# A change to a kernel

A Trainium2 kernel in raw Bass. Each change is traced through the code before it is run; then its result is given, and at the end why.

## The inputs

From the reference program:

~~~python
D_MODEL = 1024
BATCH = 1
SEQ = 512
DEPTH = 4
DEC_BATCH = 8
DEC_SEQ = 8
PAST_LEN = 1024
PAGE_SIZE = 128
N_MIXERS = 3
N_GMLP_LAYERS = (DEPTH + 2) // 3
N_CONV_LAYERS = (DEPTH + 1) // 3
N_MLA_LAYERS = DEPTH // 3
ALPHA = (2.0 * DEPTH) ** 0.25
BETA = (8.0 * DEPTH) ** -0.25
LN_EPS = 1e-5
RMS_EPS = 1e-6
GMLP_DIM = 2 * D_MODEL
GMLP_GROUPS = 8
GMLP_CHUNK = 128
CONV_WIDTH = 31
MLA_HEADS = 8
MLA_Q_RANK = 384
MLA_KV_RANK = 256
MLA_NOPE = 128
MLA_ROPE = 64
MLA_V = 128
ROPE_THETA = 10000.0
Q_BLOCK = 128
MLA_SCALE = (MLA_NOPE + MLA_ROPE) ** -0.5
FFN_DIM = ((8 * D_MODEL + 3 * 256 - 1) // (3 * 256)) * 256
kernel_name = 'hybrid_gmlp_conformer_mla_adaln_deepnorm_step'
~~~

The reference program's inputs, by name, type and shape:

~~~text
x_prompt: float32 [1, 512, 1024]
x_sample: float32 [8, 8, 1024]
cache_ckv: float32 [1, 80, 128, 256]
cache_krope: float32 [1, 80, 128, 64]
state_conv: float32 [1, 8, 30, 1024]
page_table: int32 [8, 8]
c_prompt: float32 [1, 1024]
c_sample: float32 [8, 1024]
ada_w: float32 [4, 1024, 6144]
ada_b: float32 [4, 6144]
ln_mix_g: float32 [4, 1024]
ln_mix_b: float32 [4, 1024]
ln_ffn_g: float32 [4, 1024]
ln_ffn_b: float32 [4, 1024]
ffn_w_gate: float32 [4, 1024, 2816]
ffn_w_up: float32 [4, 1024, 2816]
ffn_w_down: float32 [4, 2816, 1024]
gmlp_w_in: float32 [2, 1024, 4096]
gmlp_ln_g: float32 [2, 2048]
gmlp_ln_b: float32 [2, 2048]
gmlp_w_s: float32 [2, 8, 128, 128]
gmlp_b_s: float32 [2, 8, 128]
gmlp_w_out: float32 [2, 2048, 1024]
conv_w_pw1: float32 [1, 1024, 2048]
conv_b_pw1: float32 [1, 2048]
conv_w_dw: float32 [1, 31, 1024]
conv_b_dw: float32 [1, 1024]
conv_ln_g: float32 [1, 1024]
conv_ln_b: float32 [1, 1024]
conv_w_pw2: float32 [1, 1024, 1024]
conv_b_pw2: float32 [1, 1024]
mla_w_down: float32 [1, 1024, 704]
mla_g_q: float32 [1, 384]
mla_g_kv: float32 [1, 256]
mla_w_uq: float32 [1, 384, 1536]
mla_w_uk: float32 [1, 256, 8, 128]
mla_w_uv: float32 [1, 256, 8, 128]
mla_w_o: float32 [1, 1024, 1024]
~~~

## The kernel

This version passes the check below. Parts that the changes do not touch are left out, as marked.

~~~python
from contextlib import ExitStack
import numpy as np
import concourse.bass as bass
from concourse import mybir
F32 = mybir.dt.float32
F32R = mybir.dt.float32r
I32 = mybir.dt.int32
ACT = mybir.ActivationFunctionType
ALU = mybir.AluOpType
AX = mybir.AxisListType
P = 128
D = 1024
KT = D // P
SEQ = 512
DEC_B, DEC_T = 8, 8
NS = DEC_B * DEC_T
TOK = SEQ + NS
HALF = TOK // 2
HP = SEQ - HALF
TT = 5
DEPTH = 4
NC = 1 + DEC_B
ADA_M = 6 * KT
FFN = 2816
GDIM = 2048
GROUPS = 8
# ... lines 27 to 39 left out
UNIT = 1024
SLOTS, BANKS = 5, 4
# ... lines 42 to 50 left out
RING_T = 4
# ... lines 52 to 57 left out
    def up(self, k=1):
        self.n += k
        return self.n
# ... lines 61 to 64 left out
def half_cols(h):
    return slice(h * HALF, (h + 1) * HALF)
def trunk(nc, A, O):
    ctx = ExitStack()
    with ctx:
        def sem(name):
            return ctx.enter_context(nc.semaphore(name))
        top = [-(-nc.sbuf_base // 64) * 64]
        def at(name, shape, dt, offset):
            return nc.alloc_sbuf_tensor_at(name, shape, dt, offset=offset)
        def size(shape):
            n = 4
            for s in shape[1:]:
                n *= s
            return -(-n // 64) * 64
        def sb(name, shape, dt=F32):
            t = at(name, shape, dt, top[0])
            top[0] += size(shape)
            return t
        def region(nbytes):
            start = top[0]
            top[0] += nbytes
            return start
        class Place:
            def __init__(self, start, nbytes, tag):
                self.at, self.end, self.tag = start, start + nbytes, tag
            def __call__(self, name, shape, dt=F32):
                t = at(name, shape, dt, self.at)
                self.at += size(shape)
                assert self.at <= self.end, (self.tag, name, self.at - self.end)
                return t
        ident = sb("ident", [P, P])
        ones = sb("ones", [P, P])
        xa = sb("xa", [P, KT, TOK])
        par = sb("par", [P, C_END])
        cs = sb("cs", [P, RING_T, KT, NC])
        cb = sb("cb", [P, RING_T, KT, NC])
        ag = sb("ag", [P, 2 * DEPTH + 1, KT])
        ab = sb("ab", [P, 2 * DEPTH + 1, KT])
# ... lines 104 to 112 stand in the diff
        w_lo = sb("w_lo", [P, SLOTS, UNIT], F32R)
        w_raw = at("w_raw", [P, SLOTS, UNIT], F32, top[0] - size([P, SLOTS, UNIT]))
        HB = 2 * KT * TOK * 4
        h_at = region(HB)
        h_hi = at("h_hi", [P, KT, TOK], F32R, h_at)
        h_lo = at("h_lo", [P, KT, TOK], F32R, h_at + HB // 2)
        a_at = region(HB)
        a_hi = at("a_hi", [P, KT, TOK], F32R, a_at)
        a_lo = at("a_lo", [P, KT, TOK], F32R, a_at + HB // 2)
        LNB = 4 * TOK * 8
        ln_at = region(LNB)
# ... lines 124 to 134 left out
        sq = at("sq", [P, KT, TOK], F32, h_at + HB // 2)
        s_at = top[0]
        SB = nc.sbuf_usable_end - s_at
        HFB = 2 * 4 * HALF * 4
        hf_at = s_at + (SB - HFB) // 64 * 64
        hf = at("hf", [P, 2, 4, HALF], F32, hf_at)
        sp0 = Place(s_at, SB, "setup")
        x_in = sp0("x_in", [P, TT, D])
        stage = sp0("stage", [P, 4, P])
        sp1 = Place(s_at, SB, "gmlp")
        v_sb = sp1("v_sb", [P, TT, GDIM])
        wsT = sp1("wsT", [P, GROUPS, P])
# ... lines 147 to 155 stand in the diff
        ws_raw = ga("ws_raw", [P, GROUPS, P])
        wss_raw = ga("wss_raw", [NS, GROUPS, P])
        tril = ga("tril", [P, P])
        ada_w0 = ga("ada_w0", [P, ADA0, 2048])
        bst = ga("bst", [P, TT, GROUPS, 6])
        sp2 = Place(s_at, SB, "conv")
        full = sp2("full", [P, 2, FULL])
        yc = sp2("yc", [P, KT, TOK])
        stT = sp2("stT", [P, KT, DEC_B * CTX])
        snew = sp2("snew", [P, 2, NS])
        wdT = sp2("wdT", [P, KT, CW])
        st = sp2("st", [NS + CTX, D])
# ... lines 168 to 224 left out
        pb = ctx.enter_context(nc.psum_tensor("pb", [P, 8, 512], F32))
# ... lines 226 to 234 left out
        acc_ready = sem("acc_ready")
        acc_free = sem("acc_free")
        aux_ready = sem("aux_ready")
        aux_free = sem("aux_free")
# ... lines 239 to 248 left out
        a_ready = sem("a_ready")
# ... lines 250 to 255 left out
        yc_ready = sem("yc_ready")
        var_ready = sem("var_ready")
        std_ready = sem("std_ready")
        sg_ready = sem("sg_ready")
        v_ready = sem("v_ready")
        ws_in = sem("ws_in")
# ... lines 262 to 267 stand in the diff
        full_ready = sem("full_ready")
        wd_ready = sem("wd_ready")
        diag_free = sem("diag_free")
        diag_ready = sem("diag_ready")
        st_ready = sem("st_ready")
        d_ready = sem("d_ready")
# ... lines 274 to 294 left out
        def one(t, m, cols=slice(None)):
            return t[:, m, cols]
        def per_row(t, e, m):
            r = t[:, e % RING_T, m, :]
            return r[:, 0:1], r[:, 1:NC].unsqueeze(2).to_broadcast([P, DEC_B, DEC_T])
        def bt(ap):
            return ap.rearrange("p (b t) -> p b t", b=DEC_B)
# ... lines 302 to 322 left out
        plan = Plan()
# ... lines 324 to 327 left out
        def plan_down_norm(w, k0, kt, by_half=False):
# ... lines 329 to 434 left out
        def _(sp):
# ... lines 436 to 445 left out
            for name in ("conv_b_pw1", "conv_b_dw", "conv_ln_g", "conv_ln_b", "conv_b_pw2", "c_prompt", "c_sample"):
                src = A[name].rearrange("l (m c) -> (l m) c", c=P)
# ... lines 448 to 451 left out
            for dst, src in loads:
                sp.dma_start(dst, src).then_inc(const_in, 16)
            U = Tally()
            def load_to(end):
                while U.n < end:
                    u = U.n
                    s = u % SLOTS
                    if u >= SLOTS:
                        sp.wait_ge(acc_ready, plan.freed[u - SLOTS])
                    at_ = 0
                    for src in plan.srcs[u]:
                        words = src.shape[1] * src.shape[2]
                        sp.dma_start(w_raw[:, s, at_:at_ + words].rearrange("p (k n) -> p k n", k=src.shape[1]), src
                                     ).then_inc(raw_full[s], 16)
                        at_ += words
                    U.up()
# ... lines 468 to 478 left out
            def ffn(l):
# ... lines 480 to 491 left out
                load_to(plan.mark[l, "end"])
            ada_to(0, KT)
            a_n = Tally()
            for l in range(DEPTH):
                j, t = l // 3, 2 * l
                if l % 3 == 0:
                    for gg in range(GROUPS):
                        load_to(plan.mark[l, "v", gg])
                        if l == 0:
                            ada_to(0, KT + sum(ADA_V[:gg]) + ADA0)
                    sp.wait_ge(h_ready, 4 * t + 4)
                    for ph in range(2):
                        for g in range(4 * ph, 4 * ph + 4):
                            load_to(plan.mark[l, ph, 2 * (g % 4)])
                            sp.wait_ge(a_ready, 8 + a_n.n - 4)
                            for n, name in enumerate(("gmlp_ln_g", "gmlp_ln_b")):
                                sp.dma_start(gbt[:, g % 2, n, :], A[name][j, g * 256:(g + 1) * 256]
                                             .partition_broadcast(P)).then_inc(gb_full[g % 2], 16)
                            sp.dma_start(bsb[:, g % 2, :], A["gmlp_b_s"][j, g:g + 1, :]
                                         .broadcast_to([P, P])).then_inc(gb_full[g % 2], 16)
                            a_n.up(4)
                elif l % 3 == 1:
                    a_n.up(16)
                else:
                    load_to(plan.mark[l, "q"])
# ... lines 517 to 535 left out
                    sp.wait_ge(nm_ready, 4 * HEADS + DEC_B // 2)
# ... lines 537 to 549 left out
            for n in range(2):
                sp.wait_ge(vo_done[n], VOUTS * 16 + 16)
            sp.wait_ge(kv_out, 64)
        @block.gpsimd
        def _(pool):
            DG = Tally()
            def split_to(end):
                while U.n < end:
# ... lines 558 to 562 left out
                    nc.gpsimd.tensor_tensor(w_lo[:, s, 0:w], w_raw[:, s, 0:w], w_hi[:, s, 0:w].bitcast(F32),
                                            ALU.subtract).then_inc(split_full, 1)
                    U.up()
            U = Tally()
# ... lines 567 to 607 left out
        def _(pe):
            pe.sem_inc(diag_free, 2)
            U, G, X, AR, PR, AT, AB = [Tally() for _ in range(7)]
            def take_units(k):
                pe.wait_ge(split_full, U.n + k)
                slots = [(U.n + n) % SLOTS for n in range(k)]
                U.up(k)
                return slots
            def mm(out, lhsT, rhs, start, stop):
                return nc.tensor.matmul(out, lhsT, rhs, start=start, stop=stop)
# ... lines 618 to 639 left out
            def acc_bank():
                pe.wait_ge(acc_free, G.n + 1)
                return G.n % BANKS
            def aux_bank():
                pe.wait_ge(aux_free, X.n + 1)
                return BANKS + X.n % BANKS
            def product(out, ks, w_at, m_hi, m_lo, w_moves=False):
                n = len(ks)
                for q, k in enumerate(ks):
                    s, cols = w_at(k)
# ... lines 650 to 655 left out
            def half_product(slot, kt, h, act, waits=None, a_waits=None):
                b = acc_bank()
                hi, lo = act
                if waits is not None or a_waits is not None:
                    for k in range(kt):
                        if k % 4 == 0 and a_waits is None:
                            pe.wait_ge(h_ready, 4 * waits + 2 * h + k // 4 + 1)
                        elif k % 4 == 0:
                            pe.wait_ge(a_ready, 8 + a_waits + 8 * h + k + 4)
                        for e, (w, a) in enumerate(((w_hi, hi), (w_hi, lo), (w_lo, hi))):
                            last = mm(pb[:, b, 0:HALF], w[:, slot, k * P:(k + 1) * P], a[:, k, half_cols(h)],
                                      k == 0 and e == 0, k == kt - 1 and e == 2)
                else:
                    last = product(pb[:, b, 0:HALF], range(kt), lambda k: (slot, slice(k * P, (k + 1) * P)),
                                   lambda k: hi[:, k, half_cols(h)], lambda k: lo[:, k, half_cols(h)])
                last.then_inc(acc_ready, 1)
                G.up()
            def transposes(parts):
                b = aux_bank()
                for n, (c0, src) in enumerate(parts):
                    rows, cols = src.shape
# ... lines 677 to 686 stand in the diff
            def two_banks(t, h):
                banks = []
                for _ in range(2):
                    banks.append(aux_bank())
                    X.up()
                stat_banks[t, h] = banks
                return [pb[:, b, 0:HALF] for b in banks]
            def second_stats():
                mean_p, sq_p = two_banks(NT.n, 1)
                cols = half_cols(1)
# ... lines 697 to 700 left out
                mm(mean_p, ones[:], part[:, 0, 1, cols], False, True).then_inc(mean_ready, 1)
                mm(sq_p, ones[:], part[:, 1, 1, cols], False, True).then_inc(aux_ready, 1)
# ... lines 703 to 706 left out
            def first_four(t, h, step, units=None):
                for part_ in range(2):
                    pe.wait_ge(h_ready, 4 * t + 2 * h + part_ + 1)
                    for i in range(4):
                        if part_ == 0:
                            if units is not None and i % 2 == 0:
                                units(i // 2)
                            pe.wait_ge(acc_free, G.n + i + 1)
                        for k in range(4 * part_, 4 * part_ + 4):
                            last = step(i, k, (G.n + i) % BANKS)
                        if part_:
                            last.then_inc(acc_ready, 1)
# ... lines 719 to 741 left out
            def conv_stats(h):
                mean_p, sq_p = two_banks("conv", h)
                cols = half_cols(h)
# ... lines 745 to 751 left out
            def down_norm(kt, turn=False, by_half=False):
                slots = []
                for m in range(4):
                    slots += take_units(1)
                    if by_half:
                        half_product(slots[m], kt, 0, (a_hi, a_lo), a_waits=AR.n - 16)
                        continue
                    for h in range(2):
                        pe.wait_ge(a_ready, 8 + AR.n - 1 + h)
                        half_product(slots[m], kt, h, (a_hi, a_lo))
                    if turn and m == 1:
                        ada_turn()
                if by_half:
                    for s in slots:
                        half_product(s, kt, 1, (a_hi, a_lo), a_waits=AR.n - 16)
                slots = []
                for m in range(4):
                    slots += take_units(1)
                    half_product(slots[m], kt, 0, (a_hi, a_lo))
                mean_p, sq_p = two_banks(NT.n, 0)
                cols = half_cols(0)
                pe.wait_ge(part_ready, PT.n + 1)
                mm(mean_p, ones[:], part[:, 0, 0, cols], True, False)
                mm(sq_p, ones[:], part[:, 1, 0, cols], True, False)
                b = acc_bank()
                for k in range(kt):
                    for e, (w, a) in enumerate(((w_hi, a_hi), (w_hi, a_lo), (w_lo, a_hi))):
                        last = mm(pb[:, b, 0:HALF], w[:, slots[0], k * P:(k + 1) * P], a[:, k, half_cols(1)],
                                  k == 0 and e == 0, k == kt - 1 and e == 2)
                    if k == kt // 2 - 1:
                        pe.wait_ge(part_ready, PT.n + 3)
                        mm(mean_p, ones[:], part[:, 0, 1, cols], False, False)
                        pe.wait_ge(y_ready, YR.n + 4)
                        mm(mean_p, ones[:], xa[:, 7, cols], False, True).then_inc(mean_ready, 1)
                        mm(sq_p, ones[:], part[:, 1, 1, cols], False, False)
                        pe.wait_ge(sq_ready, SQ.n + 4)
                        mm(sq_p, ones[:], sq[:, 7, cols], False, True).then_inc(aux_ready, 1)
                last.then_inc(acc_ready, 1)
                G.up()
                for m in range(1, 4):
                    half_product(slots[m], kt, 1, (a_hi, a_lo))
            def gate_up(first, count, wait_h, fresh, more):
# ... lines 794 to 798 left out
                for m in range(2 * fresh, count):
                    s_a, s_b = take_units(2)
                    for h in range(2):
                        for s in (s_a, s_b):
                            half_product(s, KT, h, (h_hi, h_lo))
# ... lines 804 to 806 left out
            for n, rows in enumerate((P, DEPTH * ADA_M - P, P, C_END - C_PW1)):
                transposes([(0, stage[0:rows, n, :])])
            for tt in range(TT):
                rows = P if tt < 4 else NS
                for q in range(2):
                    transposes([(i * P, x_in[0:rows, tt, (4 * q + i) * P:(4 * q + i + 1) * P]) for i in range(4)])
# ... lines 813 to 818 stand in the diff
                for h in range(2):
                    first_tokens(t, h, slots, (256, 256))
                for n, (gg, tt) in enumerate(first_order(GROUPS)):
                    if n < 8:
                        if l == 0 and (gg, tt) == (0, TT - 1):
                            ada_pairs(ADA_V[0])
                        continue
                    if gg not in slots:
                        slots[gg] = take_units(2)
                    b = acc_bank()
                    product(pb[:, b, 0:256], range(KT),
                            lambda k: (slots[gg][k // 4], slice(k % 4 * 256, k % 4 * 256 + 256)),
                            lambda k: h_hi[:, k, token_tile(tt)], lambda k: h_lo[:, k, token_tile(tt)],
                            w_moves=True).then_inc(acc_ready, 1)
# ... lines 833 to 866 stand in the diff
                t = 2 * l
                def state_turns():
                    pe.wait_ge(st_in_full, 48)
                    transposes([(k * CW, wd_in[:, k * P:(k + 1) * P]) for k in range(KT)])
                    for k in range(KT):
                        transposes([(n * 4 * CTX, st_in[:, n, k * P:(k + 1) * P]) for n in range(2)])
# ... lines 873 to 876 left out
                for m in range(KT):
# ... lines 878 to 888 left out
                    last.then_inc(aux_ready, 1)
# ... lines 890 to 897 left out
            def tok_major(chunk, tt, kts, hi, lo):
                slots, slot_of, n = chunk
                b = acc_bank()
                product(pb[:, b, 0:n], range(kts),
                        lambda k: (slots[slot_of(k)[0]], slice(slot_of(k)[1] * n, (slot_of(k)[1] + 1) * n)),
                        lambda k: hi[:, k, token_tile(tt)], lambda k: lo[:, k, token_tile(tt)],
                        w_moves=True).then_inc(acc_ready, 1)
                G.up()
            def mla(l):
# ... lines 907 to 921 left out
                for k in range(6):
                    def src(tt):
# ... lines 924 to 1081 left out
            for tt in range(TT):
                pe.wait_ge(xa_ready, 16 * 2 * DEPTH + (8 if tt < 2 else 16))
                cols = slice(tt * P, min((tt + 1) * P, TOK))
# ... lines 1085 to 1092 left out
        def _(act):
            fn = nc.scalar.activation
            G, Q, SV, VNA, KA = Tally(), Tally(), Tally(), Tally(), Tally()
# ... lines 1096 to 1103 left out
            def down_norm():
                square(0, 4, 0)
                square(0, 4, 1)
                square(4, 7, 0)
                square(7, 8, 0)
                G.up(16)
# ... lines 1110 to 1115 left out
            def apply(t, early, loads=None):
                for h in range(2):
# ... lines 1118 to 1122 left out
                    for g in range(2):
# ... lines 1124 to 1126 left out
                        for i in range(4):
# ... lines 1128 to 1130 left out
                            for dst in (hf[:, g, i, 0:w], h_hi[:, m, h * HALF:h * HALF + w]):
                                last = fn(dst, xa[:, m, h * HALF:h * HALF + w], ACT.Identity,
                                          scale=cs[:, t % RING_T, m, 0:1], bias=cb[:, t % RING_T, m, 0:1])
# ... lines 1134 to 1140 left out
            def residuals(t):
                act.wait_ge(h_ready, 4 * (t + 1))
                for h in range(2):
                    for m in range(KT):
                        fn(xa[:, m, half_cols(h)], xa[:, m, half_cols(h)], ACT.Identity,
                           scale=ag[:, t, m:m + 1], bias=ab[:, t, m:m + 1]).then_inc(xa_ready, 1)
            def final():
                t = 2 * DEPTH
                for h in range(2):
                    deviation(t, h)
                    for m in range(KT):
                        if m % 2 == 0:
                            act.wait_ge(n_ready, 8 * t + 4 * h + m // 2 + 1)
                        fn(xa[:, m, half_cols(h)], xa[:, m, half_cols(h)], ACT.Identity,
                           scale=ag[:, t, m:m + 1], bias=ab[:, t, m:m + 1]).then_inc(xa_ready, 1)
                    if h == 0:
                        square(4, 8, 1)
            def gate(q, b, func, **kw):
                act.wait_ge(acc_free, G.n - 2 + BANKS)
                act.wait_ge(acc_ready, G.n + 1)
                fn(sg[:, q, :], pb[:, b, 0:HALF], func, **kw).then_inc(sg_ready, 1)
# ... lines 1162 to 1173 left out
            def conv_gate(m, q):
                act.wait_ge(acc_free, G.n - 2 + BANKS)
                act.wait_ge(acc_ready, G.n + 2)
                fn(sg[:, q, :], pb[:, (G.n + 1) % BANKS, 0:HALF], ACT.Sigmoid, bias=one1(par, m, C_PW1 + KT)
                   ).then_inc(sg_ready, 1)
                G.up(2)
            def gmlp_v(gg, tt):
                act.wait_ge(acc_ready, G.n + 1)
                fn(v_sb[:, tt, gg * 256:(gg + 1) * 256], pb[:, G.n % BANKS, 0:256], ACT.Gelu).then_inc(v_ready, 1)
# ... lines 1183 to 1186 left out
            def gmlp(l):
                j, ws = l // 3, A["gmlp_w_s"][l // 3]
                act.wait_ge(ws_zero, j + 1)
                act.dma_start(ws_raw[:], ws.rearrange("g t s -> t g s")).then_inc(ws_in, 16)
                act.dma_start(tril[:], A["c_tril"]).then_inc(ws_in, 16)
                for b in range(DEC_B):
                    act.dma_start(wss_raw[8 * b:8 * b + 8, :, NS + 8 * b:NS + 8 * b + 8],
                                  ws[:, 0:8, 0:8].rearrange("g t s -> t g s")).then_inc(ws_in, 16)
                for n, (gg, tt) in enumerate(first_order(GROUPS)):
                    if n == 10:
                        residuals(2 * l)
                    if n >= 4:
# ... lines 1199 to 1220 stand in the diff
                for n in range(2):
                    act.dma_start(st_in[:, n, :], st[n * 4 * CTX:(n + 1) * 4 * CTX]).then_inc(st_in_full, 16)
                act.dma_start(wd_in[:], A["conv_w_dw"][0]).then_inc(st_in_full, 16)
                act.dma_start(O["new_conv_sample"][0, :, 0:CTX - DEC_T, :],
                              A["state_conv"][0, :, DEC_T:, :]).then_inc(out_done, 16)
            def conv_first():
                for m in range(2):
                    conv_gate(m, m)
            def conv(l):
                conv_first()
                residuals(2 * l)
                for m in range(KT):
# ... lines 1233 to 1235 left out
                    fn(sqy[:, m % 2, :], yc[:, m, :], ACT.Square).then_inc(ysq_ready, 1)
# ... lines 1237 to 1240 left out
                act.dma_start(O["new_conv_prompt"][0, 0], st_p).then_inc(out_done, 16)
                act.dma_start(O["new_conv_sample"][0, :, CTX - DEC_T:, :], st_s).then_inc(out_done, 16)
                for h in range(2):
                    deviation("conv", h)
                for h in range(2):
                    for g in range(2):
                        n = 2 * h + g
                        act.wait_ge(yn_ready, n + 1)
                        if n >= 2:
                            act.wait_ge(a_ready, KA.n + 8 + 4 * (n - 1))
                        for i in range(4):
                            m = 4 * g + i
                            last = fn(hf[:, g, i, :], yc[:, m, half_cols(h)], ACT.Silu,
                                      scale=par[:, C_CG + m:C_CG + m + 1], bias=par[:, C_CB + m:C_CB + m + 1])
# ... lines 1255 to 1265 left out
            def mla(l):
# ... lines 1267 to 1306 left out
                for p in range(DEC_B // 2):
                    act.wait_ge(nm_ready, NA + p + 1)
                    for q in range(3):
                        k0, k1 = (q * 512, (q + 1) * 512) if q < 2 else (PAST, PAST + P)
                        fn(sp_[:, k0:k1], pb[:, score_banks[p][q], 0:k1 - k0], ACT.Exp, scale=SCALE,
                           bias=satt[:, 0:1], accum_out=satt[:, 1 + q:2 + q])
# ... lines 1313 to 1334 left out
        def _(dve):
            v = nc.vector
            G, X, XR, SG = Tally(), Tally(), Tally(), Tally()
            ST, SQ, GB = Tally(), Tally(), [Tally(), Tally()]
            def aux():
                dve.wait_ge(aux_ready, XR.up())
                b = BANKS + X.n % BANKS
                X.up()
                return b
            def split(hi, lo, src):
                v.tensor_copy(hi, src)
                dve.drain()
                return v.tensor_tensor(lo, src, hi.bitcast(F32), ALU.subtract)
# ... lines 1348 to 1371 left out
            AG, AC, PR = Tally(), Tally(), Tally()
# ... lines 1373 to 1377 left out
            def ada_coefs(l, g):
                def add(dst, e):
# ... lines 1380 to 1384 left out
                def scaled(t):
                    n = t % 2
                    tr = t % RING_T
                    if t:
                        gain, bias = [ln_rows(2 * (1 - n) + e, l - 1 + n).unsqueeze(2).to_broadcast([P, KT, NC])
# ... lines 1390 to 1422 left out
            SQ, HF = Tally(), Tally()
            def add_norm(e, m, h):
                gp, gs = per_row(gate, e, m)
                dve.wait_ge(acc_ready, G.n + 1)
                ps = pb[:, G.n % BANKS, 0:HALF]
                w = HP if h else HALF
                y = one(xa, m, slice(h * HALF, h * HALF + w))
                if h:
                    v.tensor_tensor(bt(ps[:, HP:HALF]), bt(ps[:, HP:HALF]), gs, ALU.mult)
                last_ = v.scalar_tensor_tensor(out=y, in0=ps[:, 0:w], scalar=gp, in1=y, op0=ALU.mult, op1=ALU.add)
                if h:
                    dve.drain()
                    ys = one(xa, m, slice(SEQ, TOK))
                    last_ = v.tensor_tensor(ys, ys, ps[:, HP:HALF], ALU.add)
                last_.then_inc(acc_free, 1)
                G.up()
# ... lines 1439 to 1476 left out
            def halves(h, g):
# ... lines 1478 to 1482 left out
                v.tensor_tensor(h_lo[:, ms, half_cols(h)], hf[:, g], h_hi[:, ms, half_cols(h)].bitcast(F32),
                                ALU.subtract).then_inc(h_ready, 1)
            def down_norm(e, early=None, turn=False, by_half=False):
# ... lines 1486 to 1529 left out
                second.invert()
                for g in range(2):
                    for m0 in (4 * g, 4 * g + 2):
                        second.normalise(m0, m0 + 2)
                    if not last:
                        samples(t, g)
                        if g == 0:
# ... lines 1537 to 1564 stand in the diff
                v.tensor_tensor(pr[:, q, :], pb[:, (G.n + 1) % BANKS, 0:HALF], sg[:, q, :], ALU.mult
                                ).then_inc(acc_free, 2)
                G.up(2)
            def gated_split(m, h, q):
                dve.drain()
                split(one(a_hi, m, half_cols(h)), one(a_lo, m, half_cols(h)), pr[:, q, :]).then_inc(a_ready, 1)
            def gated(m, h, q):
                gated_product(h, q)
                gated_split(m, h, q)
            def ffn_first():
# ... lines 1575 to 1588 left out
            def gmlp_v(gg, tt):
                dve.wait_ge(v_ready, VV.up())
                v.bn_stats(bst[:, tt, gg, :], v_sb[:, tt, gg * 256:(gg + 1) * 256]).then_inc(acc_free, 1)
                G.up()
            def gmlp_first():
                for n in range(4):
                    gmlp_v(n // 2, n % 2)
            def gmlp(l):
                j = l // 3
                v.memset(wss_raw[:], 0.0).then_inc(ws_zero, 1)
                for n, (gg, tt) in enumerate(first_order(GROUPS)):
                    if n >= 4:
# ... lines 1601 to 1670 stand in the diff
                dve.wait_ge(acc_ready, G.n + 2)
                dve.wait_ge(sg_ready, SG.up())
                ps = pb[:, G.n % BANKS, 0:HALF]
                w = HALF if h == 0 else HP
                if h:
                    v.scalar_tensor_tensor(out=snew[:, m % 2, :], in0=ps[:, HP:HALF], scalar=b1,
                                           in1=sg[:, q, HP:HALF], op0=ALU.add, op1=ALU.mult)
                v.scalar_tensor_tensor(out=full[:, m % 2, CTX + h * HALF:CTX + h * HALF + w],
                                       in0=ps[:, 0:w], scalar=b1, in1=sg[:, q, 0:w],
                                       op0=ALU.add, op1=ALU.mult).then_inc(acc_free, 2)
# ... lines 1681 to 1684 left out
            def conv(l):
# ... lines 1686 to 1688 left out
                v.tensor_copy(wdT[:].rearrange("p k w -> p (k w)"), pb[:, aux(), 0:KT * CW]).then_inc(aux_free, 1)
                for m in range(KT):
                    v.tensor_copy(stT[:, m, :], pb[:, aux(), 0:DEC_B * CTX]).then_inc(aux_free, 1)
# ... lines 1692 to 1701 left out
                def taps(m):
                    yp, ys = one(yc, m, slice(0, SEQ)), bt(one(yc, m, slice(SEQ, TOK)))
# ... lines 1704 to 1715 left out
                    v.reduce_sum(ys, prods[m % 2][:], AX.X).then_inc(prod_used, 1)
                    v.scalar_tensor_tensor(out=yp, in0=pb[:, aux(), :], scalar=bd, in1=yp, op0=ALU.add, op1=ALU.add)
                    dve.drain().then_inc(aux_free, 2)
# ... lines 1719 to 1721 left out
                    for dst, n, c0 in ((st_p, CTX, 0), (st_s, NS, P)):
                        last_ = v.tensor_copy(dst[:, m * P:(m + 1) * P], pb[0:n, b, c0:c0 + P])
                    last_.then_inc(aux_free, 1)
# ... lines 1725 to 1757 left out
            def mla(l):
# ... lines 1759 to 1790 left out
                for k in range(6):
                    for n, (cols, src) in enumerate(((slice(0, SEQ), slice(0, SEQ)), (slice(SEQ, TOK), slice(NS, P)))):
                        ps = pb[:, aux(), src]
# ... lines 1794 to 1825 left out
                def evac_absorbed(h):
                    for c in range(2):
                        for hf_ in range(2):
                            dve.wait_ge(acc_ready, G.n + 1)
                            ps = pb[:, G.n % BANKS, 0:HALF]
# ... lines 1831 to 2006 left out
def kernel(**inputs):
# ... lines 2008 to 2011 left out
    feeds, A, O = {}, {}, {}
    for name, a in arrays.items():
        feeds["in_" + name] = a
        A[name] = nc.dram_tensor("in_" + name, a.shape, mybir.dt.from_np(a.dtype), kind="ExternalInput").ap()
    for name, shape in OUTS_.items():
        O[name] = nc.dram_tensor("out_" + name, shape, F32, kind="ExternalOutput").ap()
# ... lines 2018 to 2020 left out
~~~

## The check

Each version is built for the chip and then run in the instruction-level simulator with its race detector on. The run must end, and the outputs must be finite and agree with the reference within bounds. A version can fail by a data race, a semaphore race, a deadlock, NaN or inf, wrong values, a read of memory that it has not written, or a refusal by the build. The simulator fills memory that was never written with NaN and refuses most reads of bytes that still belong to an earlier tile.

## Change 1, to the kernel above

~~~diff
--- before.py
+++ after.py
@@ -104,9 +104,9 @@
         gate = sb("gate", [P, RING_T, KT, NC])
         cact = sb("cact", [P, KT, CP])
         mtmp = sb("mtmp", [P, KT, NC])
-        ada_row = sb("ada_row", [P, 512])
+        ada_row_at = region(size([P, TOK]))
+        ada_row = at("ada_row", [P, 512], F32, ada_row_at)
         epsl = sb("epsl", [P, 2])
-        smt = sb("smt", [P, NS])
         pt_sb = sb("pt_sb", [1, DEC_B * PAGES], I32)
         w_hi_at = top[0]
         w_hi = sb("w_hi", [P, SLOTS, UNIT], F32R)
@@ -147,9 +147,10 @@
         wssT = sp1("wssT", [P, GROUPS, NS])
         bag = sp1("bag", [P, TT, 2])
         vrs = sp1("vrs", [P, TT])
+        vnb = sp1("vnb", [P, TT])
         gl = Place(ln_at, LNB, "gmlp-ln")
         vn = gl("vn", [P, 2, TT, 256])
-        u_sb = gl("u_sb", [P, TOK])
+        u_sb = (gl("u_sb0", [P, TOK]), at("u_sb1", [P, TOK], F32, ada_row_at))
         gbt = gl("gbt", [P, 2, 2, 256])
         bsb = gl("bsb", [P, 2, P])
         ga = Place(a_at, HB, "gmlp-act")
@@ -262,6 +263,8 @@
         ws_zero = sem("ws_zero")
         ws_ready = sem("ws_ready")
         gb_full = [sem(f"gb_full{i}") for i in range(2)]
+        vr_ready = sem("vr_ready")
+        vh_ready = sem("vh_ready")
         vn_ready = sem("vn_ready")
         vo_done = [sem(f"vo_done{i}") for i in range(2)]
         st_in_full = sem("st_in_full")
@@ -677,10 +680,21 @@
                     last = nc.tensor.transpose(pb[0:cols, b, c0:c0 + rows], src, ident[0:rows, 0:rows])
                 last.then_inc(aux_ready, 1)
                 X.up()
-            def down(kt):
+            def down(kt, late=0):
                 for m in range(KT):
                     (s,) = take_units(1)
                     for h in range(2):
+                        if m == 0 and h == 0 and late:
+                            b = acc_bank()
+                            for k in range(kt):
+                                if k in (0, kt - late):
+                                    pe.wait_ge(a_ready, 8 + AR.n - 2 * (late if k == 0 else 0))
+                                for e, (w, a) in enumerate(((w_hi, a_hi), (w_hi, a_lo), (w_lo, a_hi))):
+                                    last = mm(pb[:, b, 0:HALF], w[:, s, k * P:(k + 1) * P], a[:, k, 0:HALF],
+                                              k == 0 and e == 0, k == kt - 1 and e == 2)
+                            last.then_inc(acc_ready, 1)
+                            G.up()
+                            continue
                         pe.wait_ge(a_ready, 8 + AR.n - 1 + h)
                         half_product(s, kt, h, (a_hi, a_lo))
             PT, YR, SQ, NT = Tally(), Tally(), Tally(), Tally(1)
@@ -813,6 +827,11 @@
             pe.wait_ge(act_c, 1)
             ada_pairs(KT)
             ada_turn()
+            def spatial_turns(l):
+                pe.wait_ge(ws_ready, l // 3 + 1)
+                for q in range(2):
+                    transposes([(i * P, ws_raw[:, 4 * q + i, :]) for i in range(4)])
+                transposes([(g * NS, wss_raw[:, g, :]) for g in range(GROUPS)])
             def gmlp(l):
                 t = 2 * l
                 slots = {}
@@ -833,34 +852,37 @@
                     G.up()
                     if l == 0 and tt == TT - 1:
                         ada_pairs(ADA_V[gg])
-                pe.wait_ge(ws_ready, l // 3 + 1)
-                for q in range(2):
-                    transposes([(i * P, ws_raw[:, 4 * q + i, :]) for i in range(4)])
-                transposes([(g * NS, wss_raw[:, g, :]) for g in range(GROUPS)])
+                    if (gg, tt) == (3, TT - 1):
+                        spatial_turns(l)
                 if l == 0:
                     ada_turn()
+                def gated_u(i):
+                    (s,) = take_units(1)
+                    for h in range(2):
+                        half_product(s, KT, h, (h_hi, h_lo))
+                def spatial(i):
+                    g, mt = divmod(i, 2)
+                    pe.wait_ge(vn_ready, VN.n + g + 1)
+                    b = aux_bank()
+                    for tt in range(4):
+                        last = mm(pb[:, b, tt * P:(tt + 1) * P], vn[:, g % 2, tt, mt * P:(mt + 1) * P],
+                                  one(wsT, g), True, True)
+                    last.then_inc(aux_ready, 1)
+                    X.up()
+                    b = aux_bank()
+                    mm(pb[:, b, 0:NS], vn[:, g % 2, 4, mt * P:(mt + 1) * P], one(wssT, g),
+                       True, True).then_inc(aux_ready, 1)
+                    X.up()
                 for ph in range(2):
-                    for g in range(4 * ph, 4 * ph + 4):
-                        gg = g % 2
-                        VN.up()
-                        for mt in range(2):
-                            (s,) = take_units(1)
-                            for h in range(2):
-                                half_product(s, KT, h, (h_hi, h_lo))
-                            pe.wait_ge(vn_ready, VN.n)
-                            b = aux_bank()
-                            for tt in range(4):
-                                last = mm(pb[:, b, tt * P:(tt + 1) * P], vn[:, gg, tt, mt * P:(mt + 1) * P],
-                                          one(wsT, g), True, True)
-                            last.then_inc(aux_ready, 1)
-                            X.up()
-                            b = aux_bank()
-                            mm(pb[:, b, 0:NS], vn[:, gg, 4, mt * P:(mt + 1) * P], one(wssT, g),
-                               True, True).then_inc(aux_ready, 1)
-                            X.up()
+                    gated_u(8 * ph)
+                    for i in range(8 * ph, 8 * ph + 8):
+                        if i % 8 < 7:
+                            gated_u(i + 1)
+                        spatial(i)
                     AR.up(16)
                     if ph == 0:
-                        down(KT)
+                        down(KT, late=2)
+                VN.up(GROUPS)
                 down_norm(KT)
             VN = Tally()
             def conv(l):
@@ -1199,22 +1221,38 @@
                         gmlp_v(gg, tt)
                 act.wait_ge(var_ready, SV.up())
                 fn(vrs[:], bag[:, :, 1], ACT.Sqrt, bias=epsl[:, 0:1]).then_inc(std_ready, 1)
-                for ph in range(2):
-                    for g in range(4 * ph, 4 * ph + 4):
-                        gg = g % 2
-                        act.wait_ge(vn_ready, VNA.up())
-                        act.dma_start(O["new_gmlp_v_sample"][l // 3].rearrange("b t c -> (b t) c")
-                                      [:, g * 256:(g + 1) * 256], vn[NS:P, gg, 4, :]).then_inc(vo_done[gg], 16)
-                        for mt in range(2):
-                            for h in range(2):
-                                act.wait_ge(acc_ready, G.n + 1)
-                                act.wait_ge(a_ready, KA.n + 7)
-                                fn(u_sb[:, half_cols(h)], pb[:, G.n % BANKS, 0:HALF], ACT.Gelu
-                                   ).then_inc(sg_ready, 1)
-                                G.up()
-                                KA.up()
-                    if ph == 0:
+                def normalise_v(g):
+                    if g == 0:
+                        act.wait_ge(vr_ready, j + 1)
+                    act.wait_ge(vo_done[g % 2], 16 + 16 * (VNA.n + g) // 2 - 8 * (g % 2))
+                    if g >= 2:
+                        act.wait_ge(a_ready, 8 + KA.n + 4 * (g - 1))
+                    for tt in range(TT):
+                        last = fn(vn[:, g % 2, tt, :], v_sb[:, tt, g * 256:(g + 1) * 256], ACT.Identity,
+                                  scale=vrs[:, tt:tt + 1], bias=vnb[:, tt:tt + 1])
+                    last.then_inc(vh_ready, 1)
+                normalise_v(0)
+                for g in range(GROUPS):
+                    for i in (2 * g, 2 * g + 1):
+                        for h in range(2):
+                            act.wait_ge(acc_ready, G.n + 1)
+                            act.wait_ge(acc_free, BANKS + G.n)
+                            if i >= 2 and h == 0:
+                                act.wait_ge(a_ready, 8 + KA.n + 2 * (i - 1))
+                            fn(u_sb[i % 2][:, half_cols(h)], pb[:, G.n % BANKS, 0:HALF], ACT.Gelu
+                               ).then_inc(sg_ready, 1)
+                            G.up()
+                        act.drain().then_inc(acc_free, 2)
+                        if i % 2 == 0:
+                            act.wait_ge(vn_ready, VNA.n + g + 1)
+                            act.dma_start(O["new_gmlp_v_sample"][j].rearrange("b t c -> (b t) c")
+                                          [:, g * 256:(g + 1) * 256], vn[NS:P, g % 2, 4, :]).then_inc(vo_done[g % 2], 16)
+                    if g + 1 < GROUPS:
+                        normalise_v(g + 1)
+                    if g == 3:
                         G.up(16)
+                VNA.up(GROUPS)
+                KA.up(32)
                 down_norm()
             def conv_loads():
                 st = A["state_conv"][0].rearrange("b r d -> (b r) d")
@@ -1537,28 +1575,11 @@
                             early()
                         halves(1, g)
                 SQ.up(7)
-            def add_product(e, m, h):
-                gp, gs = per_row(gate, e, m)
-                if h:
-                    dve.drain()
-                dve.wait_ge(acc_ready, G.n + 1)
-                ps = pb[:, G.n % BANKS, 0:HALF]
-                w = HP if h else HALF
-                y = one(xa, m, slice(h * HALF, h * HALF + w))
-                if h:
-                    v.tensor_tensor(bt(smt[:]), bt(ps[:, HP:HALF]), gs, ALU.mult)
-                last_ = v.scalar_tensor_tensor(out=y, in0=ps[:, 0:w], scalar=gp, in1=y, op0=ALU.mult, op1=ALU.add)
-                if h:
-                    dve.drain()
-                    ys = one(xa, m, slice(SEQ, TOK))
-                    last_ = v.tensor_tensor(ys, ys, smt[:], ALU.add)
-                last_.then_inc(acc_free, 1)
-                G.up()
             def down(e):
                 dve.wait_ge(xa_ready, 16 * (e + 1))
                 for m in range(KT):
                     for h in range(2):
-                        add_product(e, m, h)
+                        add_norm(e, m, h)
             def gated_product(h, q):
                 dve.wait_ge(acc_ready, G.n + 2)
                 dve.wait_ge(sg_ready, SG.up())
@@ -1601,70 +1622,73 @@
                         gmlp_v(gg, tt)
                     if l == 0 and tt == TT - 1:
                         ada_pairs(0, ADA_V[gg])
+                    if (gg, tt) == (2, TT - 1):
+                        dve.wait_ge(ws_in, 160 * (j + 1))
+                        v.tensor_tensor(ws_raw[:], ws_raw[:], tril[:].unsqueeze(1).to_broadcast([P, GROUPS, P]),
+                                        ALU.mult)
+                        v.tensor_tensor(wss_raw[:, :, NS:], wss_raw[:, :, NS:],
+                                        tril[0:NS, 0:NS].unsqueeze(1).to_broadcast([NS, GROUPS, NS]), ALU.mult)
+                        dve.drain().then_inc(ws_ready, 1)
+                    if (gg, tt) == (4, 0):
+                        for q in range(2):
+                            v.tensor_copy(wsT[:, 4 * q:4 * q + 4, :].rearrange("p g t -> p (g t)"), pb[:, aux(), :]
+                                          ).then_inc(aux_free, 1)
+                        v.tensor_copy(wssT[:].rearrange("p g t -> p (g t)"), pb[:, aux(), :]).then_inc(aux_free, 1)
                 dve.drain()
                 for tt in range(TT):
                     v.bn_aggr(bag[:, tt, :], bst[:, tt].rearrange("p g s -> p (g s)"))
                 dve.drain().then_inc(var_ready, 1)
-                dve.wait_ge(ws_in, 160 * (j + 1))
-                v.tensor_tensor(ws_raw[:], ws_raw[:], tril[:].unsqueeze(1).to_broadcast([P, GROUPS, P]), ALU.mult)
-                v.tensor_tensor(wss_raw[:, :, NS:], wss_raw[:, :, NS:],
-                                tril[0:NS, 0:NS].unsqueeze(1).to_broadcast([NS, GROUPS, NS]), ALU.mult)
-                dve.drain().then_inc(ws_ready, 1)
                 dve.wait_ge(std_ready, ST.up())
                 v.reciprocal(vrs[:], vrs[:])
                 dve.drain()
-                for q in range(2):
-                    v.tensor_copy(wsT[:, 4 * q:4 * q + 4, :].rearrange("p g t -> p (g t)"), pb[:, aux(), :]
-                                  ).then_inc(aux_free, 1)
-                v.tensor_copy(wssT[:].rearrange("p g t -> p (g t)"), pb[:, aux(), :]).then_inc(aux_free, 1)
+                v.scalar_tensor_tensor(out=vnb[:], in0=bag[:, :, 0], scalar=-1.0, in1=vrs[:], op0=ALU.mult, op1=ALU.mult)
+                dve.drain().then_inc(vr_ready, 1)
                 if l == 0:
                     ada_coefs(0, 2)
-                for ph in range(2):
-                    for i in range(2):
-                        for gg in range(2):
-                            g = i * 2 + (4 * ph + gg)
-                            dve.wait_ge(gb_full[gg], GB[gg].up(48))
-                            dve.wait_ge(vo_done[gg], VO.n + 16)
-                            for tt in range(TT):
-                                v.tensor_scalar(vn[:, gg, tt, :], v_sb[:, tt, g * 256:(g + 1) * 256],
-                                                bag[:, tt, 0:1], vrs[:, tt:tt + 1], ALU.subtract, ALU.mult)
-                            for n, op in enumerate((ALU.mult, ALU.add)):
-                                dve.drain()
-                                last_ = v.tensor_tensor(vn[:, gg], vn[:, gg],
-                                                        gbt[:, gg, n, :].unsqueeze(1).to_broadcast([P, TT, 256]), op)
-                            last_.then_inc(vn_ready, 1)
-                            for mt in range(2):
-                                m = i * 4 + (2 * gg + mt)
-                                bp, bs_ = aux(), aux()
-                                dve.wait_ge(aux_ready, XR.n)
-                                pp = pb[:, bp, :].rearrange("p (c t) -> p c t", c=4)
-                                v.tensor_tensor(pp, pp, bsb[:, gg, :].unsqueeze(1).to_broadcast([P, 4, P]), ALU.add)
-                                ps = bt(pb[:, bs_, 0:NS])
-                                v.tensor_tensor(ps, ps, bsb[:, gg, 0:DEC_T].unsqueeze(1)
-                                                .to_broadcast([P, DEC_B, DEC_T]), ALU.add)
-                                dve.drain()
-                                for h in range(2):
-                                    dve.wait_ge(sg_ready, SG.up())
-                                    if h == 0:
-                                        v.tensor_tensor(u_sb[:, 0:HALF], u_sb[:, 0:HALF], pb[:, bp, 0:HALF], ALU.mult)
-                                    else:
-                                        v.tensor_tensor(u_sb[:, HALF:SEQ], u_sb[:, HALF:SEQ], pb[:, bp, HALF:SEQ],
-                                                        ALU.mult).then_inc(aux_free, 1)
-                                        v.tensor_tensor(u_sb[:, SEQ:], u_sb[:, SEQ:], pb[:, bs_, 0:NS], ALU.mult
-                                                        ).then_inc(aux_free, 1)
-                                    dve.drain().then_inc(acc_free, 1)
-                                    split(one(a_hi, m, half_cols(h)), one(a_lo, m, half_cols(h)), u_sb[:, half_cols(h)]
-                                          ).then_inc(a_ready, 1)
-                                    G.up()
-                            if gg:
-                                VO.up(16)
-                    if ph:
-                        for n in range(2):
-                            dve.wait_ge(vo_done[n], VO.n + 16)
-                    if ph:
-                        down_norm(2 * l, ffn_first)
-                    else:
+                def gains(g):
+                    gg = g % 2
+                    dve.wait_ge(gb_full[gg], GB[gg].up(48))
+                    dve.wait_ge(vh_ready, VO.n + g + 1)
+                    for n, op in enumerate((ALU.mult, ALU.add)):
+                        last_ = v.tensor_tensor(vn[:, gg], vn[:, gg],
+                                                gbt[:, gg, n, :].unsqueeze(1).to_broadcast([P, TT, 256]), op)
+                        dve.drain()
+                    dve.sem_inc(vn_ready, 1)
+                def gated_tile(i):
+                    g = i // 2
+                    m, q, bias = i % 8, i % 2, bsb[:, g % 2, :]
+                    bp, bs_ = aux(), aux()
+                    dve.wait_ge(aux_ready, XR.n)
+                    pp, ps = pb[:, bp, :], pb[:, bs_, 0:NS]
+                    v.tensor_tensor(pp.rearrange("p (c t) -> p c t", c=4), pp.rearrange("p (c t) -> p c t", c=4),
+                                    bias.unsqueeze(1).to_broadcast([P, 4, P]), ALU.add)
+                    v.tensor_tensor(bt(ps), bt(ps), bias[:, 0:DEC_T].unsqueeze(1).to_broadcast([P, DEC_B, DEC_T]),
+                                    ALU.add)
+                    dve.drain()
+                    dve.wait_ge(sg_ready, SG.up(2))
+                    parts = ((slice(0, SEQ), pp), (slice(SEQ, TOK), ps))
+                    for cols, src in parts:
+                        v.tensor_tensor(src, u_sb[q][:, cols], src, ALU.mult)
+                    dve.drain()
+                    for cols, src in parts:
+                        v.tensor_copy(a_hi[:, m, cols], src)
+                    dve.drain()
+                    for cols, src in parts:
+                        last_ = v.tensor_tensor(a_lo[:, m, cols], src, a_hi[:, m, cols].bitcast(F32), ALU.subtract)
+                    dve.drain().then_inc(a_ready, 2)
+                    dve.sem_inc(aux_free, 2)
+                    G.up(2)
+                gains(0)
+                for i in range(16):
+                    gated_tile(i)
+                    if i % 2 == 0 and i < 14:
+                        gains(i // 2 + 1)
+                    if i == 7:
                         down(2 * l)
+                VO.up(GROUPS)
+                for n in range(2):
+                    dve.wait_ge(vo_done[n], 16 + 8 * VO.n)
+                down_norm(2 * l, ffn_first)
             VV, VO = Tally(), Tally()
             def gated_in(m, h, q):
                 b1 = one1(par, m, C_PW1)
~~~

### Trace

1. The hunks, in order.
   - Tile table: `smt` goes; `ada_row` keeps 512 words inside a 576-word region.
   - gmlp buffers: `vnb` is new; `u_sb` becomes two buffers, and `u_sb1` lies on `ada_row_at`.
   - Semaphores: `vr_ready` and `vh_ready` are new.
   - PE `down(kt, late)`: the first half product waits on `a_ready` in two stages.
   - PE `spatial_turns` moves up to (3, TT-1).
   - PE gmlp: `gated_u(i+1)` is issued before `spatial(i)`; `VN` now rises once at the end.
   - ACT gmlp: `normalise_v` writes `vn`; the Gelu loop has new waits on `acc_free` and frees the acc banks itself.
   - DVE: `add_product` is replaced by `add_norm`; mask and weight copies move up; `gains` and `gated_tile` replace the old loop, which incremented `acc_free`.

2. Space. `smt` took 64 words, 256 bytes. The `ada_row` region grows from 2048 to 2304 bytes, also 256. The common part is unchanged. `vnb` adds one 64-byte unit to the gmlp place. `u_sb0` has the old size. Nothing substantial grows.

3. Moved mask work. ACT issues two DMAs and eight block DMAs per gmlp layer, 10 x 16 = 160. DVE waits `ws_in, 160 * (j + 1)` before multiplying, then drains into `ws_ready`. PE waits `ws_ready, l // 3 + 1` before its transposes. The DVE block at (2, TT-1) depends only on the DMAs, and those were issued at the start of ACT's gmlp. The three transposes raise `aux_ready` by 3, and three `aux()` copies at (4, 0) free them. Is the aux order the same on both sides? PE issues `ada_pairs(ADA_V[3])` and then the turns, while DVE takes `ada_pairs(0, ADA_V[3])` at (3, TT-1) and the copies at (4, 0). `first_order` is not printed, but no printed line contradicts that order.

4. Who writes `vn` before `gains(0)`? `normalise_v(0)` waits `vr_ready, j + 1`. DVE gives that after the reciprocal, a drain, the `vnb` write and another drain. Thus `vrs` and `vnb` are complete. The five activations end with `vh_ready` +1, and ScalarE's queue is strict FIFO, so the last one's completion covers the earlier ones. `gains(0)` waits `vh_ready, VO.n + 0 + 1` = 1. That closes.

5. `vo_done` counts. For g=0: 16. For g=1: 16 + 16*1//2 - 8 = 16. For g=2: 16 + 16 = 32. For g=3: 16 + 24 - 8 = 32. For g=7: 16 + 56 - 8 = 64, which is the seed plus three DMAs of slot 1 (g=1, 3, 5). These match, given the seed of 16 that the old `VO.n + 16` implies. At the end of layer 0, DVE needs 16 + 64 = 80, the seed plus four DMAs. Correct.

6. `a_ready` counts. Each tile raises it by 2 and 16 tiles give 32, as before. For g=2 ACT needs 8 + 4 = 12, so tiles 0 and 1 are finished and slot 0 of `vn` is no longer read. SP's wait for g=2 is 8 + 8 - 4 = 12, consistent too. For `late=2`, AR.n is 16 after phase 0: k=0 needs 8 + 16 - 4 = 20, six tiles; k=6 needs 24, eight tiles. Both are sound.

7. Now the acc banks. What is the seed of `acc_free`? The seeding line is left out. PE's `acc_bank` waits `acc_free, G.n + 1` with `G.n % BANKS`. Group n reuses the bank of group n-4, so n+1 must equal seed + (n-3), which gives seed 4 = BANKS. The unchanged `gate` agrees: it waits `G.n - 2 + BANKS`, i.e. all but the last pair freed for the two-slot `sg`. So `acc_free` = 4 + groups freed.

8. Who frees the u groups? In the old DVE loop it was `dve.drain().then_inc(acc_free, 1)`, once per half. That line is removed; `gated_tile` increments only `a_ready` and `aux_free`. The only release left is ACT's `act.drain().then_inc(acc_free, 2)`, placed after the `for h` loop.

9. Trace tile i=0. Let g0 be the number of acc groups before it.
   - All g0 earlier groups are released by `gmlp_v`, so `acc_free` can reach 4 + g0.
   - h=0: `acc_ready` >= g0+1 is met by PE's first half product. `acc_free` >= BANKS + g0 = 4 + g0 is met. The Gelu runs, then `G.up()` makes G.n = g0+1.
   - h=1: `acc_ready` >= g0+2 is met by the second half product. The next line asks `acc_free` >= BANKS + G.n = 4 + g0 + 1.
   The value is 4 + g0.

10. Can another engine supply the missing increment? It would require releasing a group numbered g0 or later. Group g0 is released only by ACT's drain, which stands behind this wait in ACT's own program. DVE in `gated_tile(0)` waits `sg_ready, SG.up(2)`, which needs both Gelus, and it holds no `acc_free` increment before the later `down(2 * l)`. That call comes after tile 7. PE may fill g0+2 and g0+3 through `gated_u(1)`, but filling raises `acc_ready` only. For the next tile PE needs `acc_free` >= g0+5, which is also absent. No engine can move the count.

11. Is the second-half wait perhaps guarded? The guard `if i >= 2 and h == 0` covers only the `a_ready` wait. The `acc_free` wait runs on both trips of h. Having two releasing engines does not change the arithmetic either: a lawful count cannot exceed 4 + g0 while g0 is still held.

12. The remaining places, briefly. `u_sb1` on `ada_row` is first written at i=1, after the stall. `add_norm` multiplies the sample columns in PSUM, a VectorE write in fp32, which is legal. In `gated_tile`, each VectorE operation has one PSUM tensor input beside an SBUF one, also legal.

13. Weighing: the counts in steps 3 to 6 are consistent, while step 9 gives a wait that its own later line must satisfy, on every schedule, at the first tile of the first gmlp layer. ACT should stop at h=1, DVE then at `sg_ready`, and PE at `vn_ready` or the next acc bank. The residual doubt is the unprinted seed, inferred from two independent lines. The forecast is a deadlock.

Verdict before the run: it deadlocks (chance of passing: 4 in 100).

### Result

The version deadlocked.

~~~text
DeadlockException: Deadlock detected!
simulate(): machine quiescent with 44 timeline(s) still parked — deadlock:
  core 0 I-2565: parked on SemWait { wait: SyncWait { sync_type: semaphore, id: 102, ant_name: Some("raw_full0"), wait_mode: sem_ge_imm, wait_value: Some(80), wait_reg: None }, receive_overhead_ns: 35 }
  core 0 I-260: parked on SemWait { wait: SyncWait { sync_type: semaphore, id: 133, ant_name: Some("a_ready"), wait_mode: sem_ge_imm, wait_value: Some(12), wait_reg: None }, receive_overhead_ns: 0 }
  core 0 I-28111: parked on SemWait { wait: SyncWait { sync_type: semaphore, id: 120, ant_name: Some("acc_free"), wait_mode: sem_ge_imm, wait_value: Some(45), wait_reg: None }, receive_overhead_ns: 8 }
  core 0 I-30311: parked on SemWait { wait: SyncWait { sync_type: semaphore, id: 143, ant_name: Some("sg_ready"), wait_mode: sem_ge_imm, wait_value: Some(2), wait_reg: None }, receive_overhead_ns: 7 }
  core 0 I-5577: parked on SemWait { wait: SyncWait { sync_type: semaphore, id: 120, ant_name: Some("acc_free"), wait_mode: sem_ge_imm, wait_value: Some(45), wait_reg: None }, receive_overhead_ns: 29 }
[cut]
~~~

## Trying a fix

Step 9 found it. With 40 `gmlp_v` groups freed, `acc_free` stays at 44; ACT's h=1 wait asks 45, PE's third `gated_u` also 45, and DVE asks `sg_ready` 2. The wait belongs to h=0; ACT's release should also precede `sg_ready`, ordering DVE's later releases.

~~~diff
--- before.py
+++ after.py
@@ -1237,11 +1237,12 @@
                         for h in range(2):
                             act.wait_ge(acc_ready, G.n + 1)
-                            act.wait_ge(acc_free, BANKS + G.n)
+                            if h == 0:
+                                act.wait_ge(acc_free, BANKS + G.n)
                             if i >= 2 and h == 0:
                                 act.wait_ge(a_ready, 8 + KA.n + 2 * (i - 1))
-                            fn(u_sb[i % 2][:, half_cols(h)], pb[:, G.n % BANKS, 0:HALF], ACT.Gelu
-                               ).then_inc(sg_ready, 1)
+                            fn(u_sb[i % 2][:, half_cols(h)], pb[:, G.n % BANKS, 0:HALF], ACT.Gelu)
                             G.up()
                         act.drain().then_inc(acc_free, 2)
+                        act.drain().then_inc(sg_ready, 2)
                         if i % 2 == 0:
                             act.wait_ge(vn_ready, VNA.n + g + 1)
~~~

At h=0 the wait needs only earlier groups, so tile 0 passes at 44 and the drain gives 46, enough for PE. The wait still orders ACT after DVE. Since `gated_tile` waits for both halves, raising `sg_ready` by 2 after the release orders tile 15's release before `down_norm`, where the two engines' increments could otherwise race. The totals stay the same. Left-out readers of `ada_row` and hidden faults behind the stall remain the risk. Chance of passing: 80 in 100.

The patched version deadlocked.

~~~text
DeadlockException: Deadlock detected!
simulate(): machine quiescent with 18 timeline(s) still parked — deadlock:
  Core 0: SP waits for PE, PE waits for DVE, DVE waits for SP.
  Core 0: SP is stuck at I-286 (DMACopy, kernel.py:467): acc_ready (Sem119) is 56 and must be >= 58. PE I-5964 (Matmult, kernel.py:620) would add 1, but comes 5 instructions after I-5959, where PE is stuck; 920 more instructions would add to it.
  Core 0: PE is stuck at I-5959 (Matmult, kernel.py:620): a_ready (Sem133) is 22 and must be >= 24. DVE I-30466 (Drain, just before kernel.py:1471) would add 2, but comes 17 instructions after I-30445, where DVE is stuck; 220 more instructions would add to it.
  Core 0: DVE is stuck at I-30445 (EventSemaphore, just
~~~

### A second try, on top of the first

The first fault is gone: `a_ready` is 22, so seven tiles finished, and a fault hidden behind it shows. PE's 24 is the late wait of `down(KT, late=2)`, for tile 7. DVE stands before that tile's drain; its own line is cut, but it waits for SP, which fits `gb_full[0]` in `gains(4)`, called after tile 6. SP issues that load only after `load_to(plan.mark[l, 1, 0])`, whose slot wait wants `acc_ready` 58 against 56: 40 v groups and 16 u groups are done, and two `down` groups are likely missing. Those need tile 7. The change's line `if i % 2 == 0 and i < 14:` closes the cycle. `gains(4)` must follow `down`, as in the old loop; reordering SP would touch slot loads whose marks are unprinted.

~~~diff
--- before.py
+++ after.py
@@ -1683,8 +1683,9 @@
                 for i in range(16):
                     gated_tile(i)
-                    if i % 2 == 0 and i < 14:
+                    if i % 2 == 0 and i < 14 and i != 6:
                         gains(i // 2 + 1)
                     if i == 7:
                         down(2 * l)
+                        gains(4)
                 VO.up(GROUPS)
                 for n in range(2):
~~~

Tile 7 then needs no load from SP, so `a_ready` reaches 24, `down` runs, its slots free, and SP loads the gains for g=4 before DVE asks. ACT's tile 8 waits for `down`'s releases and then for `vn_ready` from `gains(4)`; neither wait closes a loop. Tile 7's release still precedes `down` through `sg_ready`. The other gains calls cross no `down`. Later phases and the left-out uses of `ada_row` remain unseen. Chance of passing: 80 in 100.

The patched version passed the check.

The pass confirms that the cycle through `gains(4)` is gone; the patched version was not run on a chip. The patch cures both faults and gives up `gains(4)` ahead of tile 7. The order of release before `sg_ready` was not tested alone. "Must follow `down`" is too strong: an earlier SP load could also break the cycle. "Before DVE asks" is not assured: DVE may ask first and wait at `gb_full[0]`.

## Why change 1 failed

The rule comes from the code: a wait must be satisfiable by increments that do not stand behind it. In ACT's Gelu loop the release stands after both halves, so half 1 may not ask for half 0's bank. Before the change ACT had no `acc_free` wait here, and DVE freed each half itself.

The second fault follows the same rule across three engines. A load that SP issues behind weight slots which only `down` frees may not be awaited by DVE before the tile that lets `down` run. The old loop kept clear of it: DVE waited for the gains of g=4 in its second phase, after `down(2 * l)`.

The release also has two engines behind it. With the release ahead of `sg_ready`, the increments that DVE gives in `down_norm` come after ACT's for tile 15; as first changed, no printed line ordered them so.

The self-wait's count would hang a chip too, because no instruction able to raise the semaphore can run. That is not run.

The trace in hindsight. The forecast was right. Step 9 decided it, and step 10 closed the escape through other engines.

The trace stopped at the first fault. Step 6 checked the `a_ready` counts, but no step set SP's slot loads for phase 1 against the early `gains(4)`. The first try's run showed a cycle of SP, PE and DVE with DVE's line cut; that it runs through `gains(4)` was read from the code, and the pass bears it out. Step 11 dealt with two releasing engines as arithmetic only and left the order of their increments open.

Step 12 is false in "each VectorE operation has one PSUM tensor input beside an SBUF one": the `v.tensor_copy(a_hi[:, m, cols], src)` operations have the PSUM input only. Their legality is unaffected.

Step 7 inferred the seed from `acc_bank` and `gate`; the 45 agrees with 4. Step 3 rested on the unprinted `first_order`, and step 5 on an unprinted seed. The result settles step 13's alternative for PE: it stands at the acc bank, past `vn_ready`.

To carry over. When the release of a bank moves to another engine and is batched after a loop, run that engine's own wait for every trip of the loop against the count reachable before the batched increment. When a wait for loaded data moves earlier, check what the loading engine has to wait for before it issues that load.
